# A change to a kernel

A Trainium2 kernel in Tile. Each change is traced through the code before it is run; then its result is given, and at the end why.

## The inputs

From the reference program:

~~~python
D_MODEL = 1024
BATCH = 1
SEQ = 1024
DEPTH = 2
N_MIXERS = 3
CHUNK = 128
NORM_EPS = 1e-6
OUT_SCALE = 0.5
SSD_EXPAND = 2
SSD_DI = SSD_EXPAND * D_MODEL
SSD_HEADDIM = 64
SSD_HEADS = SSD_DI // SSD_HEADDIM
SSD_GROUPS = 8
SSD_STATE = 128
SSD_CONV = 4
SSD_CONV_DIM = SSD_DI + 2 * SSD_GROUPS * SSD_STATE
SSD_IN = SSD_DI + SSD_CONV_DIM + SSD_HEADS
DT_MIN = 0.001
DT_MAX = 0.1
RET_HEADS = 4
RET_DK = D_MODEL // RET_HEADS
RET_DV = 2 * RET_DK
RET_DVTOT = RET_HEADS * RET_DV
RET_THETA = 10000.0
RET_IN = 2 * RET_HEADS * RET_DK + 2 * RET_DVTOT
DSA_HEADS = 16
DSA_HEADDIM = 64
DSA_KV_HEADS = 4
DSA_GQA = DSA_HEADS // DSA_KV_HEADS
DSA_WIDTH = DSA_HEADS * DSA_HEADDIM
IDX_HEADS = 16
IDX_DIM = 64
TOPK_MAX = 256
Q_BLOCK = 128
ROPE_THETA = 500000.0
ROPE_FRACTION = 4
DSA_SPLITS = (DSA_WIDTH, DSA_KV_HEADS * DSA_HEADDIM, DSA_KV_HEADS * DSA_HEADDIM,
              DSA_WIDTH, IDX_HEADS * IDX_DIM, IDX_DIM, IDX_HEADS)
DSA_IN = sum(DSA_SPLITS)
def setup_inputs(seed: int = 0) -> dict:
    key = jax.random.key(seed)
    kx, k0, k1, k2, k3, kf = jax.random.split(key, 6)
    inputs = {
        "x": jax.random.normal(kx, (BATCH, SEQ, D_MODEL), jnp.float32),
        "positions": jnp.broadcast_to(jnp.arange(SEQ, dtype=jnp.int32), (BATCH, SEQ)),
    }
    inputs.update(_ssd_params(k0, "l0_"))
    inputs.update(_ret_params(k1, "l1_"))
    inputs.update(_dsa_params(k2, "l2_"))
    inputs.update(_ssd_params(k3, "l3_"))
    inputs["final_norm"] = _gain(kf, D_MODEL)
    return inputs
def setup_inputs(seed=0):
    import zlib
    import numpy as np
    out = dict(_drawn_inputs(seed))
    spreads = {}
    factors = {'l0_norm': 3.88,
     'l0_conv_b': 3.863,
     'l0_d_skip': 8.0,
     'l0_gnorm': 5.79,
     'l1_norm': 5.175,
     'l1_gnorm': 8.0,
     'final_norm': 2.702}
    for name, (base, spread) in spreads.items():
        noise = np.random.default_rng([zlib.crc32(name.encode()), seed]).standard_normal(out[name].shape)
        drawn = base * np.exp(spread * noise) if base else spread * noise
        out[name] = __import__('jax').numpy.asarray(drawn.astype(out[name].dtype))
    for name, factor in factors.items():
        out[name] = (out[name] * factor).astype(out[name].dtype)
    return out
~~~

## The kernel

This version passes the check below. Parts that the changes do not touch are left out, as marked.

~~~python
import math
from contextlib import ExitStack
from fractions import Fraction
import numpy as np
import concourse.bacc as bacc
import concourse.bass as bass
import concourse.tile as tile
from concourse import mybir
from concourse.bass_utils import run_bass_kernel_spmd
F32 = mybir.dt.float32
F32R = mybir.dt.float32r
I32 = mybir.dt.int32
AF = mybir.ActivationFunctionType
ALU = mybir.AluOpType
PSUM = bass.MemoryType.PSUM
DRAM = bass.MemoryType.DRAM
P = 128
T = 1024
D = 1024
KT = D // P
NC = T // P
HALF = 512
EPS = 1e-6
SSD_G = 8
SSD_H = 32
SSD_HD = 64
RH = 4
DV = 512
MAGIC = 12582912.0
RSQRT_SEED = float(0x5F3759DF)
VO = dict(n0=0, gn0=8, n1=24, gn1=32, fn=48, dsk=56, cw=72, dtb=232, alog=264)
NV = 296
CO = dict(ident=0, tri=128, rowq=256, rowk=288, inv=320)
NCONST = 321
SCRATCH = 1024
LINE = 2048
XS = 1152
PAD = 1952
RPAD = 2016
# ... lines 40 to 44 left out
    for _ in range(count):
# ... lines 46 to 51 left out
        part = (rest // q) * q
# ... lines 53 to 57 left out
def merge(*seqs):
    gens = [[iter(q[0]), q[1], 0, q[2] if len(q) > 2 else 0.5] for q in seqs]
    while gens:
        gens.sort(key=lambda e: (e[2] + e[3]) / e[1])
        e = gens[0]
        try:
            next(e[0])
            e[2] += 1
        except StopIteration:
            gens.pop(0)
def take(gen, n):
    for _ in range(n):
        if next(gen, StopIteration) is StopIteration:
            return
        yield
def urgent(tc, gen):
    while True:
        with tc.high_priority():
            if next(gen, StopIteration) is StopIteration:
                return
        yield
def chain(*gens):
    for g in gens:
        yield from g
def drain(gen):
    for _ in gen:
        pass
def split(nc, hi, lo, src):
    nc.scalar.copy(hi, src)
    nc.vector.tensor_tensor(lo, src, hi.bitcast(F32), ALU.subtract)
class WStream:
    def __init__(self, nc, cx, srcs, ahead, name, pools=None):
        self.nc, self.cx, self.srcs, self.ahead, self.name = nc, cx, srcs, ahead, name
        self.pools = pools or [(cx.gp, 2)]
        self.ring = [pl for pl, n in self.pools for _ in range(n)]
        self.ready, self.next = [], 0
    def prep(self):
# ... lines 95 to 98 left out
        raw = self.cx.gp.tile([P, 1024], F32, tag="raw", bufs=self.cx.rawb, name=f"{self.name}r{i}")
# ... lines 100 to 102 left out
        hi = pool.tile([P, 1024], F32R, tag="whi", bufs=n, name=f"{self.name}h{i}")
        lo = pool.tile([P, 1024], F32R, tag="wlo", bufs=n, name=f"{self.name}l{i}")
        split(nc, hi, lo, raw)
        self.ready.append((hi, lo))
        self.next += 1
    def get(self):
        while len(self.ready) < 1 + self.ahead and self.next < len(self.srcs):
            self.prep()
        return self.ready.pop(0)
def mm3(nc, ps, ahi, alo, bhi, blo, first, last):
    nc.tensor.matmul(ps, ahi, bhi, start=first, stop=False)
    nc.tensor.matmul(ps, ahi, blo, start=False, stop=False)
    nc.tensor.matmul(ps, alo, bhi, start=False, stop=last)
class Layer0:
    def __init__(self, tc, cx):
        self.tc, self.cx, nc = tc, cx, tc.nc
        self.nc = nc
        con = cx.con
        self.es = ExitStack()
        self.ps = self.es.enter_context(tc.tile_pool(name="ps0", bufs=1, space=PSUM))
        self.sb = self.es.enter_context(tc.tile_pool(name="sb0", bufs=1, side="right"))
        self.ident = con[:, CO["ident"] : CO["ident"] + P]
        self.ones, self.ones_r = cx.ones, cx.ones_r
        self.tri = con[:, CO["tri"] : CO["tri"] + P]
        idx = {}
        for g in range(SSD_G):
            for j in range(2):
                idx[("z", g, j)] = 2 * g + j
                idx[("x", g, j)] = 16 + 2 * g + j
            idx[("B", g)] = 32 + g
            idx[("C", g)] = 40 + g
        self.steps = [[("B", 0), ("C", 0), ("x", 0, 0), ("x", 0, 1)]]
        for g in range(SSD_G):
            nxt = [("B", g + 1), ("C", g + 1), ("x", g + 1, 0), ("x", g + 1, 1)] if g + 1 < SSD_G else []
            self.steps.append(nxt + [("z", g, 0), ("z", g, 1)])
        seq = [s for st in self.steps for s in st]
        self.ws = WStream(nc, cx, [cx.w0[idx[s]] for s in seq], 1, "w0")
        self.S = [dict() for _ in range(SSD_G)]
        self.rstd = self.tile([P, T], "rstd", 1, "rstd0")
        self.dt_ps, self.first_banks = {}, []
    def tile(self, shape, tag, bufs, name):
        return self.sb.tile(shape, F32, tag=tag, bufs=bufs, name=name)
    def xtile(self, name):
        return self.cx.xs.tile([P, XS], F32, tag="xs", bufs=8, name=name)
    def load_x(self):
        nc, cx = self.nc, self.cx
        self.xr = [self.tile([P, T], "yT", 4, f"xr{k}") for k in range(4)]
        for i in range(2):
            t = self.tile([P, 2, T], "acb", 2, f"xr{4 + 2 * i}")
            self.xr += [t[:, 0, :], t[:, 1, :]]
        self.hh = [cx.act.tile([P, T], F32R, tag="act", bufs=16, name=f"hh{k}") for k in range(KT)]
        self.hl = [cx.act.tile([P, T], F32R, tag="act", bufs=16, name=f"hl{k}") for k in range(KT)]
    def split_x(self, h):
        nc, cx = self.nc, self.cx
        sl = slice(h * HALF, (h + 1) * HALF)
        if h == 0:
            self.wdt = self.tile([P, KT * SSD_H], "xdt", 2, "wdt")
# ... lines 160 to 179 left out
    def squares(self, h):
        nc, cx = self.nc, self.cx
        sl = slice(h * HALF, (h + 1) * HALF)
        for k in range(KT):
            nc.scalar.activation(self.xr[k][:, sl], self.xr[k][:, sl], AF.Square)
        n = KT
        while n > 1:
            n //= 2
            for k in range(n):
                eng = nc.vector if h and k % 2 == 0 else nc.gpsimd
                eng.tensor_tensor(self.xr[k][:, sl], self.xr[k][:, sl], self.xr[k + n][:, sl], ALU.add)
    def stats(self, h):
        nc, cx = self.nc, self.cx
        sl = slice(h * HALF, (h + 1) * HALF)
        pst = self.ps.tile([P, HALF], F32, tag="pst", bufs=1, name=f"st{h}")
        nc.tensor.matmul(pst, self.ones, self.xr[0][:, sl], start=True, stop=True)
        nc.scalar.activation(self.rstd[:, sl], pst, AF.Ln, scale=1.0 / D, bias=cx.eps)
        nc.scalar.activation(self.rstd[:, sl], self.rstd[:, sl], AF.Exp, scale=-0.5)
    def project(self, w, h, name):
        pt = self.first_banks.pop(0) if self.first_banks else self.cx.mm_tile(name)
        sl = slice(h * HALF, (h + 1) * HALF)
        for k in range(KT):
            ks = slice(k * P, (k + 1) * P)
            mm3(self.nc, pt, w[0][:, ks], w[1][:, ks], self.hh[k][:, sl], self.hl[k][:, sl], k == 0, k == KT - 1)
        return pt
    def dt_project(self, h):
        nc = self.nc
        sl = slice(h * HALF, (h + 1) * HALF)
        pt = self.dt_ps[h] = self.ps.tile([P, HALF], F32, tag="py", bufs=2, name=f"dt{h}")
        for k in range(KT):
            q = k % 4
            nc.tensor.matmul(
                pt[32 * q : 32 * q + 32], self.wdt[:, k * SSD_H : (k + 1) * SSD_H], self.xr[k][:, sl],
                start=k < 4, stop=k >= 4,
            )
    def decay(self):
        nc, cx, vec, ident = self.nc, self.cx, self.cx.vec, self.ident
        W = NC * SSD_H
        dtP = self.tile([P, T], "eab", 2, "dtP")
# ... lines 219 to 221 left out
        pre = self.tile([P, NC, SSD_H], "tof", 2, "dtpre")
# ... lines 223 to 235 left out
        pt = pre.rearrange("p c h -> p (c h)")
        small = lambda nm: self.tile([P, W], nm, 1, nm)
        temp = lambda tag, nm: self.tile([P, W], tag, 2, nm)
# ... lines 239 to 242 left out
        nc.scalar.activation(e, e, AF.Exp, scale=-1.0)
# ... lines 244 to 271 left out
        acT = self.tile([P, 2 * P], "tof", 2, "acT")
# ... lines 273 to 275 left out
        acd = cx.dram.tile([NC * SSD_H, P], F32, name="acd")
# ... lines 277 to 281 left out
        self.mask4 = self.tile([P, P], "mask4", 1, "mask4")
        nc.vector.tensor_scalar(self.mask4, self.tri, 0.25, None, ALU.mult)
        yield
    def conv_unit(self, s):
        nc, cx = self.nc, self.cx
# ... lines 287 to 298 left out
        acc = self.tile([P, T], "acc", 2, f"acc{ci}")
# ... lines 300 to 303 left out
        nc.scalar.activation(o, acc, AF.Tanh, scale=0.5)
# ... lines 305 to 307 left out
    def z_unit(self, s):
        nc = self.nc
        g, j = s[1:]
        ws = self.ws.get()
        w = self.tile([P, T], "w", 2, f"w{g}_{j}")
        for h in range(2):
            pt = self.project(ws, h, f"z{g}_{j}_{h}")
            sl = slice(h * HALF, (h + 1) * HALF)
            th = self.tile([P, HALF], "th", 1, f"tz{g}{j}{h}")
# ... lines 317 to 321 left out
    def units(self, lst):
        for s in lst:
            if s[0] == "z":
                yield from self.z_unit(s)
            else:
                yield from self.conv_unit(s)
    def load_decay(self, g, q):
        nc, st = self.nc, self.S[g]
        tensor, off = self.acd
        acb = st["acb", q] = self.tile([P, 4, 4, P], "acb", 2, f"acb{g}_{q}")
        nc.sync.dma_start(
            acb.rearrange("p c h l -> p c (h l)"),
            bass.AP(
                tensor=tensor, offset=off + (q * 4 * SSD_H + g * 4) * P,
                ap=[[0, P], [SSD_H * P, 4], [1, 4 * P]],
            ),
        )
    def front_pe(self, g, v):
        nc, st, ident = self.nc, self.S[g], self.ident
        BT, CT, X = st[("B",)], st[("C",)], [st[("x", 0)], st[("x", 1)]]
        pa = self.ps.tile([P, 2, 512], F32, tag="pa", bufs=1, name=f"pa{g}_{v}")
        for i in range(2):
            cs = slice((2 * v + i) * P, (2 * v + i + 1) * P)
            for j in range(2):
                nc.tensor.transpose(pa[:, i, j * P : (j + 1) * P], X[j][:, cs], ident)
            nc.tensor.transpose(pa[:, i, 2 * P : 3 * P], BT[:, cs], ident)
            nc.tensor.matmul(pa[:, i, 3 * P :], BT[:, cs], CT[:, cs], start=True, stop=True)
        return pa
    def front(self, g, v, pa):
# ... lines 351 to 358 left out
        bn = self.tile([P, 2, P], "bn", 2, f"bn{g}_{v}")
        cp = nc.scalar.copy(bn[:, :n, :], pa[:, :n, 2 * P : 3 * P])
        xde = self.tile([P, 2, 256], "xde", 2, f"xde{g}_{v}")
        nc.vector.tensor_tensor(hv(xde, n), hv(pa, n), bc(self.wde, n), ALU.mult)
        xdt = self.tile([P, 2, 256], "xdt", 2, f"xdt{g}_{v}")
        nc.vector.tensor_tensor(hv(xdt, 2), hv(pa, 2), bc(self.dth, 2), ALU.mult)
        cbm = self.tile([P, 2, P], "cbm", 2, f"cbm{g}_{v}")
# ... lines 366 to 369 left out
        ce = self.tile([P, 2, 4, P], "eab", 2, f"ce{g}_{v}")
        o = 0 if v else 1
        with tc.issue_after(cp.ins if hasattr(cp, "ins") else cp):
            nc.scalar.activation(ce[:, o:], m[:, o:], AF.Exp)
            for i in range(2):
                col = (2 * v + i) * SSD_H + g * 4
                for h in range(4):
# ... lines 377 to 379 left out
                    )
            nc.scalar.activation(m, m, AF.Exp, scale=-1.0)
        nc.vector.tensor_tensor(m, m, cbm[:, :, None, :].to_broadcast([P, 2, 4, P]), ALU.mult)
        c2 = st[("C",)][:, 2 * v * P : (2 * v + 2) * P].rearrange("p (c l) -> p c l", c=2)
# ... lines 384 to 387 left out
    def visit(self, k):
        nc = self.nc
        g, v = divmod(k, NC // 2)
        nx = divmod(k + 1, NC // 2) if k + 1 < SSD_G * NC // 2 else None
        if v % 2 == 0 and k:
            gq, q = divmod(k // 2 + 1, 2)
            if gq < SSD_G:
                self.load_decay(gq, q)
        if v == 0:
            self.S[g]["yT"] = [self.tile([P, T], "yT", 4, f"yT{g}_{j}") for j in range(2)]
        st = self.S[g]
        xdt, xde, bn, m, ce = self.fr
        X, yT = [st[("x", 0)], st[("x", 1)]], st["yT"]
        hv = lambda t: t.rearrange("p (h d) -> p h d", h=4)
        chunks = (2 * v, 2 * v + 1)
        grow = [c for c in chunks if c < NC - 1]
        before = {}
        pst = self.ps.tile([P, 2, 256], F32, tag="pst", bufs=1, name=f"pst{g}_{v}")
        for i, c in enumerate(grow):
            nc.tensor.matmul(pst[:, i, :], bn[:, i, :], xde[:, i, :], start=True, stop=True)
        state = st.get("state")
        for i, c in enumerate(chunks):
            before[c] = state
            if c not in grow:
                break
            s2 = self.tile([P, 256], "S", 3, f"S{g}_{c}")
            if state is None:
                nc.vector.tensor_copy(s2, pst[:, i, :])
            else:
                col = c * SSD_H + g * 4
                cd = self.cdb[:, col : col + 4].unsqueeze(2).to_broadcast([P, 4, 64])
                nc.gpsimd.tensor_tensor(hv(s2), hv(state), cd, ALU.mult)
                nc.vector.tensor_tensor(s2, s2, pst[:, i, :], ALU.add)
            state = s2
        st["state"] = state
        pa = self.front_pe(*nx) if nx else None
        py = self.ps.tile([P, 2, 2, P], F32, tag="py", bufs=2, name=f"py{g}_{v}")
        for i, c in enumerate(chunks):
            s = before[c]
            for j in range(2):
                out = [py[64 * hh : 64 * hh + 64, j, i, :] for hh in range(2)]
                for hh in range(2):
                    h = 2 * j + hh
                    nc.tensor.matmul(
                        out[hh], xdt[:, i, h * 64 : (h + 1) * 64], m[:, i, h, :], start=True, stop=s is None
                    )
                if s is not None:
                    for hh in range(2):
                        h = 2 * j + hh
                        nc.tensor.matmul(
                            out[hh], s[:, h * 64 : (h + 1) * 64], ce[:, i, h, :], start=False, stop=True
                        )
        cs = slice(2 * v * P, (2 * v + 2) * P)
        for j in range(2):
            nc.vector.scalar_tensor_tensor(
                yT[j][:, cs], X[j][:, cs], self.dsk2[:, 2 * g + j : 2 * g + j + 1],
                py[:, j].rearrange("p c l -> p (c l)"), ALU.mult, ALU.add,
            )
        self.fr = self.front(*nx, pa) if nx else None
    def visits(self):
        for k in range(SSD_G * NC // 2):
            self.visit(k)
            yield
    def norm(self, g, lo, hi):
        nc, cx, st = self.nc, self.cx, self.S[g]
        yT, n, sl = st["yT"], hi - lo, slice(lo, hi)
        for j in range(2):
            nc.vector.tensor_tensor(yT[j][:, sl], yT[j][:, sl], st[("z", j)][:, sl], ALU.mult)
        yield
        sq = [self.tile([P, T], "acc", 2, f"nsq{g}_{j}_{lo}") for j in range(2)]
        for j in range(2):
            nc.scalar.activation(sq[j][:, :n], yT[j][:, sl], AF.Square)
        nc.gpsimd.tensor_tensor(sq[0][:, :n], sq[0][:, :n], sq[1][:, :n], ALU.add)
        yield
        rs = sq[1]
        for b in range(n // HALF):
            bs = slice(b * HALF, (b + 1) * HALF)
            pn = cx.mm_tile(f"pn{g}_{lo}_{b}")
            nc.tensor.matmul(pn, self.ones, sq[0][:, bs], start=True, stop=True)
            nc.scalar.activation(rs[:, bs], pn, AF.Ln, scale=1.0 / 256, bias=cx.eps4)
        nc.scalar.activation(rs[:, :n], rs[:, :n], AF.Exp, scale=-0.5)
        for j in range(2):
            gcol = VO["gn0"] + 2 * g + j
            nc.vector.scalar_tensor_tensor(
                yT[j][:, sl], yT[j][:, sl], cx.vec[:, gcol : gcol + 1], rs[:, :n], ALU.mult, ALU.mult
            )
            nc.sync.dma_start(cx.ysp[2 * g + j][:, sl], yT[j][:, sl])
        yield
    def run(self, tail, start):
        nc, cx = self.nc, self.cx
# ... lines 478 to 482 left out
        fb = self.ps.tile([P, 2, 512], F32, tag="pa", bufs=1, name="fb")
# ... lines 484 to 496 left out
        with self.tc.manual_schedule(engines={mybir.EngineType.PE}):
# ... lines 498 to 511 left out
            for _ in range(2):
                drain(take(u, 2))
                drain(take(vs, 1))
            merge((self.norm(0, 0, T), 4, 1.0), (u, 9), (take(vs, 4), 4, 1.0))
            for g in range(2, SSD_G - 1):
                merge((self.norm(g - 1, 0, T), 4, 1.0), (self.units(self.steps[g + 1]), 12), (take(vs, 4), 4, 1.0))
            g = SSD_G - 1
            start()
            merge((self.norm(g - 1, 0, T), 4), (self.units(self.steps[g + 1]), 4), (take(vs, 2), 2, 1.0))
            nm = self.norm(g, 0, HALF)
            with self.tc.high_priority():
                drain(take(nm, 2))
            drain(take(tail, 2))
            with self.tc.high_priority():
                drain(nm)
            drain(take(vs, 1))
            drain(take(tail, 2))
            drain(vs)
            drain(take(tail, 1))
        merge((self.norm(g, HALF, T), 3), (tail, 1))
        self.es.close()
class OutProj:
    def __init__(self, tc, cx, wsrc, ysrc, name, slots, early, raw, evac, lead=1):
        self.raw = raw
        self.tc, self.cx, self.nc = tc, cx, tc.nc
        self.seq = [(0, d, i) for i in range(2) for d in range(lead)]
        self.seq += [(0, d, i) for d in range(lead, KT) for i in range(2)]
        self.seq += [(1, d, i) for d in range(KT) for i in range(2)]
        self.ws = WStream(tc.nc, cx, [wsrc[d][i] for _, d, i in self.seq], 1, name)
        self.ysrc, self.name, self.slots, self.early, self.evac = ysrc, name, slots, early, evac
        self.ys = {}
    def load(self, h, i, slots=None, raw=None):
        nc, cx = self.nc, self.cx
        if (h, i) in self.ys:
            return
        hs, ls = slots or [self.slots(i)] * 2
        rs = raw or self.raw(h)
        raw = rs[0].tile([P, 2, HALF], F32, tag=rs[1], bufs=rs[2], name=f"{self.name}yr{h}_{i}")
        for j in range(2):
            nc.sync.dma_start(raw[:, j, :], self.ysrc[2 * i + j][:, h * HALF : (h + 1) * HALF])
        hi = hs[0].tile([P, 2, HALF], F32R, tag=hs[1], bufs=hs[2], name=f"{self.name}yh{h}_{i}")
        lo = ls[0].tile([P, 2, HALF], F32R, tag=ls[1], bufs=ls[2], name=f"{self.name}yl{h}_{i}")
        split(nc, hi, lo, raw)
        self.ys[h, i] = (hi, lo)
    def gen(self):
        nc, cx = self.nc, self.cx
        pts = {}
        for h, d, i in self.seq:
            if i == 0:
                pts[d] = cx.mm_tile(f"{self.name}p{h}_{d}")
            pt = pts[d]
            w = self.ws.get()
            for kk in range(8):
                k = 8 * i + kk
                if kk % 2 == 0:
                    for a in range(k // 2, min(k // 2 + 2, 8)):
                        if h or a < 7 or k == 14:
                            self.load(h, a)
                hi, lo = self.ys[h, k // 2]
                ks = slice(kk * P, (kk + 1) * P)
                mm3(nc, pt, w[0][:, ks], w[1][:, ks], hi[:, k % 2, :], lo[:, k % 2, :], k == 0, k == 15)
            if i == 1:
                self.evac(h, d, pt)
                a = d - (KT - 1 - len(self.early))
                if h == 0 and 0 <= a < len(self.early):
                    self.load(1, a, self.early[a])
            yield
class Rope:
    def __init__(self, tc, cx, sb, tmp):
        self.nc, self.cx, self.tmp = tc.nc, cx, tmp
        self.cos = sb.tile([P, T], F32, name="cosT")
        self.sin = sb.tile([P, T], F32, name="sinT")
    def half(self, h):
        nc, cx = self.nc, self.cx
        sl = slice(h * HALF, (h + 1) * HALF)
        t1, t2 = [self.tmp.tile([P, 2, HALF], F32, tag="yraw", bufs=3, name=f"rp{i}_{h}") for i in range(2)]
        ang, na, nb, r = t1[:, 0, :], t1[:, 1, :], t2[:, 0, :], t2[:, 1, :]
        nc.sync.dma_start(r.bitcast(I32), cx.pos[:, sl].to_broadcast([P, HALF]))
        nc.vector.tensor_copy(ang, r.bitcast(I32))
        nc.vector.tensor_scalar(ang, ang, cx.con[:, CO["inv"] : CO["inv"] + 1], None, ALU.mult)
        c = [float(x) for x in two_pi_parts(6, 10)]
        big = 2048.0
        nc.vector.tensor_scalar(na, ang, 1.0 / (2 * math.pi * big), MAGIC, ALU.mult, ALU.add)
        nc.vector.tensor_scalar(na, na, MAGIC, big, ALU.subtract, ALU.mult)
        step = lambda n, v, src: nc.vector.scalar_tensor_tensor(r, n, -v, src, ALU.mult, ALU.add)
        src = ang
        for i in range(6):
            step(na, c[i], src)
            src = r
        yield
        nc.vector.tensor_scalar(nb, r, 1.0 / (2 * math.pi), MAGIC, ALU.mult, ALU.add)
        nc.vector.tensor_scalar(nb, nb, MAGIC, None, ALU.subtract)
        order = [(na, 0), (na, 1), (na, 2), (nb, 0), (na, 3), (na, 4), (nb, 2), (na, 5), (na, 6), (nb, 4), (na, 7),
                 (na, 8), (na, 9), (nb, 6)]
        src = ang
        for n, i in order:
            step(n, c[i] if n is na else c[i] + c[i + 1], src)
            src = r
            if i == 2:
                yield
        lim = 3.1415925
        nc.vector.tensor_scalar(r, r, lim, -lim, ALU.min, ALU.max)
        nc.scalar.activation(self.sin[:, sl], r, AF.Sin)
        nc.scalar.activation(r, r, AF.Abs)
        nc.scalar.activation(self.cos[:, sl], r, AF.Sin, scale=-1.0, bias=cx.halfpi)
        yield
class Layer1:
    def __init__(self, tc, cx):
        self.tc, self.cx, self.nc = tc, cx, tc.nc
        self.ident = cx.con[:, CO["ident"] : CO["ident"] + P]
        self.ones = cx.ones
        self.tri = cx.con[:, CO["tri"] : CO["tri"] + P]
        self.h, self.acc = {}, {}
    def take_h(self, h, d, pt):
        nc, cx = self.nc, self.cx
        sl = slice(h * HALF, (h + 1) * HALF)
        res = cx.tp.tile([P, HALF], F32, tag="res", bufs=2, name=f"res{h}_{d}")
        nc.sync.dma_start(res, cx.xT[d][:, sl])
        nc.vector.tensor_tensor(res, res, pt, ALU.add)
        nc.sync.dma_start(cx.h1d[d][:, sl], res)
        gain = cx.vec[:, VO["n1"] + d : VO["n1"] + d + 1]
        pool, tag, bufs = (cx.xs, "xs", 8) if h == 0 and d < 4 else (self.hpool, "h1", 12)
        ht = pool.tile([P, 2, HALF], F32R, tag=tag, bufs=bufs, name=f"h1_{h}_{d}")
        nc.scalar.activation(ht[:, 0, :], res, AF.Copy, scale=gain)
        nc.vector.scalar_tensor_tensor(ht[:, 1, :], res, gain, ht[:, 0, :].bitcast(F32), ALU.mult, ALU.subtract)
        self.h[h, d] = ht
        sq = cx.tp.tile([P, HALF], F32, tag="sq", bufs=2, name=f"hsq{h}_{d}")
        nc.scalar.activation(sq, res, AF.Square)
        if d:
            nc.vector.tensor_tensor(sq, sq, self.acc[h], ALU.add)
        self.acc[h] = sq
    def stats(self, h):
        nc, cx = self.nc, self.cx
        sl = slice(h * HALF, (h + 1) * HALF)
        rs = self.acc[h]
        pst = cx.mm_tile(f"hst{h}")
        nc.tensor.matmul(pst, self.ones, rs, start=True, stop=True)
        nc.scalar.activation(rs, pst, AF.Ln, scale=1.0 / D, bias=cx.eps)
        nc.scalar.activation(rs, rs, AF.Exp, scale=-0.5)
        for t in (self.rope.cos, self.rope.sin):
            nc.vector.tensor_tensor(t[:, sl], t[:, sl], rs, ALU.mult)
        yield
        pt = cx.mm_tile(f"hrt{h}")
        for i in range(4):
            nc.tensor.transpose(pt[:, i * P : (i + 1) * P], rs[:, i * P : (i + 1) * P], self.ident)
        nc.vector.tensor_copy(
            self.rnat[:, 4 * h : 4 * h + 4], pt.rearrange("p (i l) -> p i l", i=4)[:, :, 0]
        )
        yield
    def start(self):
        tc, cx = self.tc, self.cx
        self.es = ExitStack()
        self.ps = self.es.enter_context(tc.tile_pool(name="psL", bufs=1, space=PSUM))
        self.sb = self.es.enter_context(tc.tile_pool(name="sbL", bufs=1, reuse_waits="tile"))
        self.es.enter_context(tc.tile_pool(name="spad", bufs=1)).tile([P, 48], F32, name="spad")
        self.gB = self.es.enter_context(tc.tile_pool(name="gB", bufs=1, reuse_waits="tile"))
        seq = []
        for h in range(RH):
            seq += [cx.w1qk[4 * h + i] for i in range(4)]
            seq += [cx.w1g[4 * h + i] for i in range(4)]
            seq += [cx.w1v[4 * h + i] for i in range(4)]
        self.ws = WStream(self.nc, cx, seq, 1, "w1", [(cx.gp, 2), (self.gB, 3)])
    def tile(self, shape, tag, bufs, name, dt=F32):
        return self.sb.tile(shape, dt, tag=tag, bufs=bufs, name=name)
    def qk_unit(self, hd, which, dst):
        nc = self.nc
        w = [self.ws.get(), self.ws.get()]
        for h in range(2):
            sl = slice(h * HALF, (h + 1) * HALF)
            pp = []
            for j in range(2):
                pt = self.cx.mm_tile(f"{which}{hd}_{h}_{j}")
                for k in range(KT):
                    ks = slice(k * P, (k + 1) * P)
                    ht = self.h[h, k]
                    mm3(nc, pt, w[j][0][:, ks], w[j][1][:, ks], ht[:, 0, :], ht[:, 1, :], k == 0, k == KT - 1)
                pp.append(pt)
                if j == 0:
                    yield
            o = self.cx.xs.tile([P, 2, HALF], F32, tag="xs", bufs=8, name=f"{which}r{hd}_{h}")
            cos, sin = self.rope.cos[:, sl], self.rope.sin[:, sl]
            for j in range(2):
                t1 = self.cx.tp.tile([P, HALF], F32, tag="res", bufs=2, name=f"rt{which}{hd}{h}{j}")
                nc.vector.tensor_tensor(o[:, j, :], pp[j], cos, ALU.mult)
                nc.vector.tensor_tensor(t1, pp[1 - j], sin, ALU.mult)
                nc.vector.tensor_tensor(o[:, j, :], o[:, j, :], t1, ALU.add if j else ALU.subtract)
            dst.append(o)
            yield
    def block(self, ws, t, name):
        pt = self.cx.mm_tile(name)
        h, i = divmod(t, 4)
        ts = slice(i * P, (i + 1) * P)
        for k in range(KT):
            ht = self.h[h, k]
            w = ws[k // 2]
            ns = slice((k % 2) * HALF, (k % 2 + 1) * HALF)
            mm3(self.nc, pt, ht[:, 0, ts], ht[:, 1, ts], w[0][:, ns], w[1][:, ns], k == 0, k == KT - 1)
            if k == 3:
                yield None
        yield pt
    def head(self, hd, tail=None):
        nc, cx = self.nc, self.cx
        Q, K, G, V = [], [], [], {}
        yield from self.qk_unit(hd, "q", Q)
        yield from self.qk_unit(hd, "k", K)
        ws = [self.ws.get() for _ in range(4)]
        for t in range(NC):
            for pt in self.block(ws, t, f"g{hd}_{t}"):
                if pt is not None:
                    sg = self.tile([P, DV], "sg", 9, f"sg{hd}_{t}")
                    nc.scalar.activation(sg, pt, AF.Silu, scale=self.rnat[:, t : t + 1])
                    G.append(sg)
                yield
        ws = [self.ws.get() for _ in range(4)]
        def v_block(t):
            for pt in self.block(ws, t, f"v{hd}_{t}"):
                if pt is not None:
                    vh = self.tile([P, DV], "vh", 2, f"vh{hd}_{t}", F32R)
                    vl = self.tile([P, DV], "vl", 2, f"vl{hd}_{t}", F32R)
                    r = self.rnat[:, t : t + 1]
                    nc.scalar.activation(vh, pt, AF.Copy, scale=r)
                    nc.vector.scalar_tensor_tensor(vl, pt, r, vh.bitcast(F32), ALU.mult, ALU.subtract)
                    V[t] = (vh, vl)
                yield
        yield from v_block(0)
        fr = self.front(hd, 0, Q, K)
        st = {}
        for c in range(NC):
            nxt = v_block(c + 1) if c + 1 < NC else iter(())
            if next(nxt, 0) is None:
                yield
            nf = self.front(hd, c + 1, Q, K) if c + 1 < NC else None
            self.back(hd, c, fr, V, G, st)
            fr = nf
            drain(nxt)
            if tail is not None and c >= NC - 2:
                drain(take(tail, 2))
            yield
    def front(self, hd, c, Q, K):
        nc, cx, ident = self.nc, self.cx, self.ident
        h, i = divmod(c, 4)
        cs = slice(i * P, (i + 1) * P)
        kt, qt = K[h], Q[h]
        rowk = cx.con[:, CO["rowk"] + hd * NC + c : CO["rowk"] + hd * NC + c + 1]
        pk = self.ps.tile([P, 512], F32, tag="pk", bufs=1, name=f"pk{hd}_{c}")
        kn = None
        if c < NC - 1:
            for j in range(2):
                nc.tensor.transpose(pk[:, j * P : (j + 1) * P], kt[:, j, cs], ident)
        for j in range(2):
            nc.tensor.matmul(pk[:, 256:384], kt[:, j, cs], qt[:, j, cs], start=j == 0, stop=j == 1)
        if c < NC - 1:
            kh = self.tile([P, 256], "kh", 2, f"kh{hd}_{c}", F32R)
            kl = self.tile([P, 256], "kl", 2, f"kl{hd}_{c}", F32R)
            nc.scalar.activation(kh, pk[:, :256], AF.Copy, scale=rowk)
            nc.vector.scalar_tensor_tensor(kl, pk[:, :256], rowk, kh.bitcast(F32), ALU.mult, ALU.subtract)
            kn = (kh, kl)
        sc = self.tile([P, P], "sc", 2, f"sc{hd}_{c}")
        nc.vector.scalar_tensor_tensor(sc, pk[:, 256:384], rowk, self.tri, ALU.mult, ALU.mult)
        sh = self.tile([P, P], "sh", 2, f"sh{hd}_{c}", F32R)
        sl = self.tile([P, P], "sl", 2, f"sl{hd}_{c}", F32R)
        split(nc, sh, sl, sc)
        qs = None
        if c:
            qh = self.tile([P, 2, P], "qh", 2, f"qh{hd}_{c}", F32R)
            ql = self.tile([P, 2, P], "ql", 2, f"ql{hd}_{c}", F32R)
# ... lines 778 to 780 left out
    def back(self, hd, c, fr, V, G, st):
        nc, cx = self.nc, self.cx
# ... lines 783 to 785 left out
        po = self.ps.tile([P, DV], F32, tag="po", bufs=1, name=f"po{hd}_{c}")
        mm3(nc, po, sc[0], sc[1], vh, vl, True, c == 0)
        if c:
            sh, sl = st["S"]
            for j in range(2):
                mm3(nc, po, qs[0][:, j, :], qs[1][:, j, :], sh[:, j, :], sl[:, j, :], False, j == 1)
        if c < NC - 1:
            pS = self.ps.tile([P, 2, DV], F32, tag="S", bufs=1, name=f"pS{hd}_{c}")
            for j in range(2):
                mm3(
                    nc, pS[:, j, :], kn[0][:, j * P : (j + 1) * P], kn[1][:, j * P : (j + 1) * P], vh, vl,
                    True, True,
                )
            sh = self.tile([P, 2, DV], "Sh", 1, f"Sh{hd}_{c}", F32R)
            sl = self.tile([P, 2, DV], "Sl", 1, f"Sl{hd}_{c}", F32R)
            if c == 0:
                sf = st["f"] = self.tile([P, 2, DV], "Sf", 1, f"Sf{hd}")
                nc.vector.tensor_copy(sf, pS)
            else:
                sf = st["f"]
                nc.vector.tensor_tensor(sf, sf, pS, ALU.add)
            split(nc, sh, sl, sf)
            st["S"] = (sh, sl)
        o2 = self.tile([P, DV], "o2", 2, f"o2_{hd}_{c}")
        one = lambda n, dt=F32: self.tile([P, 1], n, 2, f"{n}{hd}_{c}", dt)
        ss, hv, y, t, iv = one("ss"), one("hv"), one("y"), one("tt"), one("iv", I32)
        nc.scalar.activation(o2, po, AF.Square, scale=rowq, accum_out=ss)
        nc.vector.tensor_scalar(ss, ss, 1.0 / DV, EPS, ALU.mult, ALU.add)
        nc.vector.tensor_scalar(iv, ss.bitcast(I32), 1, None, ALU.arith_shift_right)
        nc.vector.tensor_scalar(y.bitcast(I32), iv, -1.0, RSQRT_SEED, ALU.mult, ALU.add)
        nc.vector.tensor_scalar(hv, ss, -0.5, None, ALU.mult)
        for _ in range(3):
            nc.vector.scalar_tensor_tensor(t, y, hv, y, ALU.mult, ALU.mult)
            nc.vector.scalar_tensor_tensor(y, t, 1.5, y, ALU.add, ALU.mult)
        nc.vector.tensor_tensor(y, y, rowq, ALU.mult)
        nc.vector.scalar_tensor_tensor(o2, po, y, G[c], ALU.mult, ALU.mult)
        pr = self.ps.tile([P, 4, P], F32, tag="pr", bufs=1, name=f"pr{hd}_{c}")
        for i in range(4):
            nc.tensor.transpose(pr[:, i, :], o2[:, i * P : (i + 1) * P], self.ident)
        oT = self.tile([P, 4, P], "oT", 2, f"oT{hd}_{c}")
        gn = cx.vec[:, VO["gn1"] + 4 * hd : VO["gn1"] + 4 * hd + 4]
        nc.vector.tensor_tensor(oT, pr, gn.unsqueeze(2).to_broadcast([P, 4, P]), ALU.mult)
        for i in range(4):
            nc.sync.dma_start(cx.osp[4 * hd + i][:, c * P : (c + 1) * P], oT[:, i, :])
class Final:
    def __init__(self, tc, cx, sb, outT):
        self.nc, self.cx, self.sb, self.outT = tc.nc, cx, sb, outT
        self.acc, self.keep, self.last = {}, {}, {}
        self.ones = cx.ones
    def evac(self, h, d, pt):
        nc, cx = self.nc, self.cx
        sl = slice(h * HALF, (h + 1) * HALF)
        r = self.sb.tile([P, HALF], F32, tag="sg", bufs=9, name=f"h2_{h}_{d}")
        nc.sync.dma_start(r, cx.h1d[d][:, sl])
        nc.vector.tensor_tensor(r, r, pt, ALU.add)
        self.keep[h, d] = r
        sq = cx.tp.tile([P, HALF], F32, tag="sq", bufs=2, name=f"fsq{h}_{d}")
        nc.scalar.activation(sq, r, AF.Square)
        gain = cx.vec[:, VO["fn"] + d : VO["fn"] + d + 1]
        nc.scalar.activation(r, r, AF.Copy, scale=gain)
        if h and d == KT - 2:
            self.cx.tc.keep_in_program_order(
                nc.scalar.preload_act_table_set("natural_log_exp_and_others")
            )
        if d == KT - 1:
            self.last[h] = sq
            return
        if d:
            nc.vector.tensor_tensor(sq, sq, self.acc[h], ALU.add)
        self.acc[h] = sq
    def norm(self, h):
        nc, cx = self.nc, self.cx
        sl = slice(h * HALF, (h + 1) * HALF)
        pst = cx.mm_tile(f"fst{h}")
        nc.tensor.matmul(pst, self.ones, self.acc[h], start=True, stop=False)
        nc.tensor.matmul(pst, self.ones, self.last[h], start=False, stop=True)
        rs = cx.tp.tile([P, HALF], F32, tag="res", bufs=2, name=f"frs{h}")
        nc.scalar.activation(rs, pst, AF.Ln, scale=1.0 / D, bias=cx.eps)
        nc.scalar.activation(rs, rs, AF.Exp, scale=-0.5)
        for k in range(KT):
            r = self.keep[h, k]
            nc.vector.tensor_tensor(r, r, rs, ALU.mult)
            (nc.sync if k % 2 else nc.scalar).dma_start(self.outT[k][:, sl], r)
def body(tc, aps):
    nc = tc.nc
    cx = Ctx()
    cx.tc = tc
    cx.xT, cx.w0, cx.pos = aps["xT"], aps["w0"], aps["pos"]
    cx.wdt = aps["wdt"]
    cx.w1qk, cx.w1g, cx.w1v = aps["w1qk"], aps["w1g"], aps["w1v"]
    with ExitStack() as es:
        cpool = es.enter_context(tc.tile_pool(name="cpool", bufs=1))
        cx.gp = es.enter_context(tc.tile_pool(name="gp", bufs=1))
        cx.dram = es.enter_context(tc.tile_pool(name="dram", bufs=1, space=DRAM))
        cx.mm = es.enter_context(tc.tile_pool(name="mm", bufs=1, space=PSUM))
        cx.mm_tile = lambda name: cx.mm.tile([P, HALF], F32, tag="mm", bufs=3, name=name)
        cx.tp = es.enter_context(tc.tile_pool(name="tp", bufs=1))
        cx.rawb = 2
        cx.vec = cpool.tile([P, NV], F32, name="vec")
        cx.con = cpool.tile([P, NCONST], F32, name="con")
        nc.sync.dma_start(cx.vec, aps["vec"])
        cx.con_src = aps["con"]
        cx.ones_r = cpool.tile([P, P], F32R, name="ones_r")
        cx.ones = cx.ones_r.bitcast(F32)
        nc.gpsimd.memset(cx.ones, 1.0)
        cst = cpool.tile([P, 3], F32, name="cst")
        cpool.tile([P, PAD // 4], F32, name="pad")
        for i, (nm, v) in enumerate((("eps", EPS), ("eps4", 4 * EPS), ("halfpi", math.pi / 2))):
            nc.gpsimd.memset(cst[:, i : i + 1], v)
            setattr(cx, nm, cst[:, i : i + 1])
        cx.ysp = [cx.dram.tile([P, T], F32, name=f"ysp{k}") for k in range(16)]
        cx.osp = [cx.dram.tile([P, T], F32, name=f"osp{k}") for k in range(16)]
        cx.h1d = [cx.dram.tile([P, T], F32, name=f"h1d{k}") for k in range(KT)]
        rpad = es.enter_context(tc.tile_pool(name="rpad", bufs=1, side="right"))
        rpad.tile([P, RPAD // 4], F32, name="rpad")
        cx.xs = es.enter_context(tc.tile_pool(name="xs", bufs=1, side="right"))
        act_es = ExitStack()
        cx.act = act_es.enter_context(tc.tile_pool(name="actp", bufs=1))
        l0 = Layer0(tc, cx)
        l1 = Layer1(tc, cx)
        op0 = OutProj(tc, cx, aps["w0o"], cx.ysp, "o0", lambda i: (cx.act, "act", 16), [], lambda h: (l0.sb, "yT", 4), l1.take_h, 3)
        g0 = op0.gen()
        def start():
            slot = (cx.xs, "xs", 8)
            for i in range(2):
                op0.load(0, i, (slot, slot), (cx.gp, "raw", 2))
        l0.run(take(g0, 6), start)
        hpool = es.enter_context(tc.tile_pool(name="hp", bufs=1, side="right", reuse_waits="tile"))
        with tc.tile_pool(name="tmp0", bufs=1, side="right", reuse_waits="tile") as tmp:
            l1.hpool = hpool
            l1.rnat = hpool.tile([P, P], F32, name="rnat")
            l1.rope = rope = Rope(tc, cx, hpool, tmp)
            slot = (tmp, "early", 2)
            op0.early = [(slot, slot)]
            op0.raw = lambda h: (tmp, "yraw", 3)
            merge((take(g0, 7), 7), (rope.half(0), 3))
            drain(take(g0, 5))
            merge((take(g0, 4), 4), (l1.stats(0), 2))
            merge((take(g0, 6), 6), (rope.half(1), 3))
            drain(g0)
        act_es.close()
        l1.start()
        hd = l1.head(0)
        merge((take(hd, 3), 3), (l1.stats(1), 2))
        drain(hd)
        for i in range(1, RH - 1):
            drain(l1.head(i))
        fin = Final(tc, cx, l1.sb, aps["outT"])
        xs, h1, sg = (cx.xs, "xs", 8), (hpool, "h1", 12), (l1.sb, "Sf", 1)
        op1 = OutProj(
            tc, cx, aps["w1o"], cx.osp, "o1", lambda i: xs if i < 2 else h1,
            [(xs, (l1.sb, "Sh", 1)), (xs, (l1.sb, "Sl", 1))], lambda h: xs, fin.evac,
        )
        g1 = op1.gen()
        drain(l1.head(RH - 1, g1))
        drain(take(g1, 14))
        drain(take(g1, 2))
        fin.norm(0)
        drain(g1)
        fin.norm(1)
        l1.es.close()
def pack(i):
    f = np.float32
    g = {k: np.asarray(v) for k, v in i.items()}
    out = {}
    out["xT"] = np.ascontiguousarray(g["x"][0].T).reshape(KT, P, T)
    out["pos"] = np.ascontiguousarray(g["positions"])
    w = g["l0_w_in"].reshape(KT, P, -1)
    wp = w[:, :, :6144].reshape(KT, P, 48, P).transpose(2, 1, 0, 3)
    out["w0"] = np.ascontiguousarray(wp).reshape(48, P, KT * P)
    out["wdt"] = np.ascontiguousarray(w[:, :, 6144:].transpose(1, 0, 2)).reshape(P, KT * SSD_H)
    for name, src in (("w0o", "l0_w_out"), ("w1o", "l1_w_out")):
        out[name] = np.ascontiguousarray(
            g[src].reshape(2, 8, P, 8, P).transpose(3, 0, 2, 1, 4)
        ).reshape(8, 2, P, 1024)
    w = g["l1_w_in"]
    qk = w[:, :2048].reshape(KT, P, 2, RH, 2, P).transpose(3, 2, 4, 1, 0, 5)
    out["w1qk"] = np.ascontiguousarray(qk).reshape(16, P, KT * P)
    for name, at in (("w1v", 2048), ("w1g", 4096)):
        blk = w[:, at : at + 2048].reshape(4, 2, P, RH, DV).transpose(3, 0, 2, 1, 4)
        out[name] = np.ascontiguousarray(blk).reshape(16, P, 2 * DV)
    v = np.zeros((P, NV), f)
    def put(name, a):
        v[:, VO[name] : VO[name] + a.shape[1]] = a
    cols = lambda a: a.reshape(-1, P).T
    put("n0", cols(g["l0_norm"]))
    put("gn0", cols(g["l0_gnorm"]))
    put("n1", cols(g["l1_norm"]))
    put("gn1", cols(g["l1_gnorm"]))
    put("fn", cols(g["final_norm"]))
    put("dsk", cols(np.repeat(g["l0_d_skip"], SSD_HD)))
    cwb = np.concatenate([g["l0_conv_w"], g["l0_conv_b"][None]], 0)
    put("cw", cwb.reshape(5, 32, P).transpose(2, 1, 0).reshape(P, 160))
    put("dtb", np.broadcast_to(g["l0_dt_bias"], (P, SSD_H)))
    put("alog", np.broadcast_to(g["l0_a_log"], (P, SSD_H)))
    out["vec"] = v
    con = np.zeros((P, NCONST), f)
    con[:, CO["ident"] : CO["ident"] + P] = np.eye(P)
    con[:, CO["tri"] : CO["tri"] + P] = np.triu(np.ones((P, P)))
    lg = np.log1p(-np.exp2(-5.0 - np.arange(RH))).astype(f).astype(np.float64)
    t = np.arange(T).reshape(NC, P).T
    for h in range(RH):
        con[:, CO["rowq"] + h * NC : CO["rowq"] + (h + 1) * NC] = np.exp((t + 1) * lg[h])
        con[:, CO["rowk"] + h * NC : CO["rowk"] + (h + 1) * NC] = np.exp(-(t + 1) * lg[h]) / 16.0
    frac = (np.arange(P, dtype=f) / f(P - 1)).astype(np.float64)
    con[:, CO["inv"]] = f(1.0) / (10000.0 ** frac).astype(f)
    out["con"] = con
    return out
def kernel(**inputs):
    arrays = pack(inputs)
    nc = bacc.Bacc("TRN2", target_bir_lowering=False, num_devices=1, dynamic_dma_scratch_size=SCRATCH)
    aps = {
        k: nc.dram_tensor(k, a.shape, mybir.dt.from_np(a.dtype), kind="ExternalInput").ap()
        for k, a in arrays.items()
    }
    aps["outT"] = nc.dram_tensor("outT", (KT, P, T), F32, kind="ExternalOutput").ap()
    with tile.TileContext(nc, schedule_with_timeline_sim=True) as tc:
        body(tc, aps)
    if not nc.is_finalized():
        nc.finalize()
    r = run_bass_kernel_spmd(nc, [arrays], core_ids=[0])
    outT = r.results[0]["outT"].reshape(D, T)
    return np.ascontiguousarray(outT.T)[None]
~~~

## The check

Each version is built for the chip and then run in the instruction-level simulator with its race detector on. The run must end, and the outputs must be finite and agree with the reference within bounds. A version can fail by a data race, a semaphore race, a deadlock, NaN or inf, wrong values, a read of memory that it has not written, or a refusal by the build. The simulator fills memory that was never written with NaN and refuses most reads of bytes that still belong to an earlier tile. Tile gives a tile its slot at its first write; tiles of one tag take their slots in the order in which the code first writes them, while other ready work may be reordered; a deadlock over slots is found when the kernel is built.

## Change 1, to the kernel above

~~~diff
--- before.py
+++ after.py
@@ -531,8 +531,8 @@
         merge((self.norm(g, HALF, T), 3), (tail, 1))
         self.es.close()
 class OutProj:
-    def __init__(self, tc, cx, wsrc, ysrc, name, slots, early, raw, evac, lead=1):
-        self.raw = raw
+    def __init__(self, tc, cx, wsrc, ysrc, name, slots, early, raw, evac, lead=1, finish=None):
+        self.raw, self.finish = raw, finish
         self.tc, self.cx, self.nc = tc, cx, tc.nc
         self.seq = [(0, d, i) for i in range(2) for d in range(lead)]
         self.seq += [(0, d, i) for d in range(lead, KT) for i in range(2)]
@@ -553,29 +553,46 @@
         lo = ls[0].tile([P, 2, HALF], F32R, tag=ls[1], bufs=ls[2], name=f"{self.name}yl{h}_{i}")
         split(nc, hi, lo, raw)
         self.ys[h, i] = (hi, lo)
+    def part(self, h, d, i, pt, w, cols):
+        for kk in range(8):
+            k = 8 * i + kk
+            if kk % 2 == 0:
+                for a in range(k // 2, min(k // 2 + 2, 8)):
+                    if h or a < 7 or k == 14:
+                        self.load(h, a)
+            hi, lo = self.ys[h, k // 2]
+            ks = slice(kk * P, (kk + 1) * P)
+            mm3(
+                self.nc, pt[:, cols], w[0][:, ks], w[1][:, ks], hi[:, k % 2, cols], lo[:, k % 2, cols],
+                k == 0, k == 15,
+            )
     def gen(self):
         nc, cx = self.nc, self.cx
         pts = {}
+        whole = slice(0, HALF)
         for h, d, i in self.seq:
+            if self.finish and h and d == KT - 1:
+                break
             if i == 0:
                 pts[d] = cx.mm_tile(f"{self.name}p{h}_{d}")
             pt = pts[d]
-            w = self.ws.get()
-            for kk in range(8):
-                k = 8 * i + kk
-                if kk % 2 == 0:
-                    for a in range(k // 2, min(k // 2 + 2, 8)):
-                        if h or a < 7 or k == 14:
-                            self.load(h, a)
-                hi, lo = self.ys[h, k // 2]
-                ks = slice(kk * P, (kk + 1) * P)
-                mm3(nc, pt, w[0][:, ks], w[1][:, ks], hi[:, k % 2, :], lo[:, k % 2, :], k == 0, k == 15)
+            self.part(h, d, i, pt, self.ws.get(), whole)
             if i == 1:
-                self.evac(h, d, pt)
+                self.evac(h, d, pt, whole)
                 a = d - (KT - 1 - len(self.early))
                 if h == 0 and 0 <= a < len(self.early):
                     self.load(1, a, self.early[a])
             yield
+        if self.finish:
+            ws = [self.ws.get() for _ in range(2)]
+            for q in range(2):
+                cols = slice(q * 256, (q + 1) * 256)
+                pt = cx.mm_tile(f"{self.name}p1_{KT - 1}_{q}")
+                for i in range(2):
+                    self.part(1, KT - 1, i, pt, ws[i], cols)
+                self.evac(1, KT - 1, pt, cols)
+                self.finish(cols)
+                yield
 class Rope:
     def __init__(self, tc, cx, sb, tmp):
         self.nc, self.cx, self.tmp = tc.nc, cx, tmp
@@ -622,7 +639,7 @@
         self.ones = cx.ones
         self.tri = cx.con[:, CO["tri"] : CO["tri"] + P]
         self.h, self.acc = {}, {}
-    def take_h(self, h, d, pt):
+    def take_h(self, h, d, pt, cols):
         nc, cx = self.nc, self.cx
         sl = slice(h * HALF, (h + 1) * HALF)
         res = cx.tp.tile([P, HALF], F32, tag="res", bufs=2, name=f"res{h}_{d}")
@@ -830,42 +847,42 @@
 class Final:
     def __init__(self, tc, cx, sb, outT):
         self.nc, self.cx, self.sb, self.outT = tc.nc, cx, sb, outT
-        self.acc, self.keep, self.last = {}, {}, {}
+        self.acc, self.keep = {}, {}
         self.ones = cx.ones
-    def evac(self, h, d, pt):
+    def evac(self, h, d, pt, cols):
         nc, cx = self.nc, self.cx
         sl = slice(h * HALF, (h + 1) * HALF)
-        r = self.sb.tile([P, HALF], F32, tag="sg", bufs=9, name=f"h2_{h}_{d}")
-        nc.sync.dma_start(r, cx.h1d[d][:, sl])
-        nc.vector.tensor_tensor(r, r, pt, ALU.add)
-        self.keep[h, d] = r
-        sq = cx.tp.tile([P, HALF], F32, tag="sq", bufs=2, name=f"fsq{h}_{d}")
-        nc.scalar.activation(sq, r, AF.Square)
+        if (h, d) not in self.keep:
+            r = self.keep[h, d] = self.sb.tile([P, HALF], F32, tag="sg", bufs=9, name=f"h2_{h}_{d}")
+            nc.sync.dma_start(r, cx.h1d[d][:, sl])
+            self.sq = cx.tp.tile([P, HALF], F32, tag="sq", bufs=2, name=f"fsq{h}_{d}")
+        r, sq = self.keep[h, d], self.sq
+        nc.vector.tensor_tensor(r[:, cols], r[:, cols], pt[:, cols], ALU.add)
+        nc.scalar.activation(sq[:, cols], r[:, cols], AF.Square)
         gain = cx.vec[:, VO["fn"] + d : VO["fn"] + d + 1]
-        nc.scalar.activation(r, r, AF.Copy, scale=gain)
+        nc.scalar.activation(r[:, cols], r[:, cols], AF.Copy, scale=gain)
         if h and d == KT - 2:
             self.cx.tc.keep_in_program_order(
                 nc.scalar.preload_act_table_set("natural_log_exp_and_others")
             )
         if d == KT - 1:
-            self.last[h] = sq
             return
         if d:
             nc.vector.tensor_tensor(sq, sq, self.acc[h], ALU.add)
         self.acc[h] = sq
-    def norm(self, h):
-        nc, cx = self.nc, self.cx
-        sl = slice(h * HALF, (h + 1) * HALF)
-        pst = cx.mm_tile(f"fst{h}")
-        nc.tensor.matmul(pst, self.ones, self.acc[h], start=True, stop=False)
-        nc.tensor.matmul(pst, self.ones, self.last[h], start=False, stop=True)
-        rs = cx.tp.tile([P, HALF], F32, tag="res", bufs=2, name=f"frs{h}")
-        nc.scalar.activation(rs, pst, AF.Ln, scale=1.0 / D, bias=cx.eps)
-        nc.scalar.activation(rs, rs, AF.Exp, scale=-0.5)
+    def norm(self, h, cols):
+        nc, cx = self.nc, self.cx
+        out = slice(h * HALF + cols.start, h * HALF + cols.stop)
+        pst = cx.mm_tile(f"fst{h}_{cols.start}")
+        nc.tensor.matmul(pst[:, cols], self.ones, self.acc[h][:, cols], start=True, stop=False)
+        nc.tensor.matmul(pst[:, cols], self.ones, self.sq[:, cols], start=False, stop=True)
+        rs = cx.tp.tile([P, HALF], F32, tag="res", bufs=2, name=f"frs{h}_{cols.start}")
+        nc.scalar.activation(rs[:, cols], pst[:, cols], AF.Ln, scale=1.0 / D, bias=cx.eps)
+        nc.scalar.activation(rs[:, cols], rs[:, cols], AF.Exp, scale=-0.5)
         for k in range(KT):
             r = self.keep[h, k]
-            nc.vector.tensor_tensor(r, r, rs, ALU.mult)
-            (nc.sync if k % 2 else nc.scalar).dma_start(self.outT[k][:, sl], r)
+            nc.vector.tensor_tensor(r[:, cols], r[:, cols], rs[:, cols], ALU.mult)
+            (nc.sync if k % 2 else nc.scalar).dma_start(self.outT[k][:, out], r[:, cols])
 def body(tc, aps):
     nc = tc.nc
     cx = Ctx()
@@ -934,15 +951,14 @@
         xs, h1, sg = (cx.xs, "xs", 8), (hpool, "h1", 12), (l1.sb, "Sf", 1)
         op1 = OutProj(
             tc, cx, aps["w1o"], cx.osp, "o1", lambda i: xs if i < 2 else h1,
-            [(xs, (l1.sb, "Sh", 1)), (xs, (l1.sb, "Sl", 1))], lambda h: xs, fin.evac,
+            [(xs, (l1.sb, "Sh", 1)), (xs, (l1.sb, "Sl", 1))], lambda h: xs, fin.evac, 1, lambda cols: fin.norm(1, cols),
         )
         g1 = op1.gen()
         drain(l1.head(RH - 1, g1))
         drain(take(g1, 14))
         drain(take(g1, 2))
-        fin.norm(0)
+        fin.norm(0, slice(0, HALF))
         drain(g1)
-        fin.norm(1)
         l1.es.close()
 def pack(i):
     f = np.float32
~~~

### Trace

1. Hunks, in the diff's order.
 - `OutProj.__init__` gains `finish=None` and stores it.
 - The inner matmul loop moves to `part(h, d, i, pt, w, cols)`, with operands sliced by `cols`. It touches the `mm` PSUM tiles, the `ys` tiles and the weights.
 - `gen` breaks at `h and d == KT - 1` if `finish` is set. It then does d=7 in two 256-column passes, each with its own `mm` tile, and calls `self.finish(cols)`.
 - `take_h` gains an unused `cols`.
 - `Final.__init__` drops `self.last`. `evac` creates `r` (tag `sg`, 9 slots) and `self.sq` (tag `sq`, 2 slots) at the first visit of (h, d), then works on column slices.
 - `norm(h, cols)` reads `self.acc[h]` and `self.sq` in place of `self.last[h]`.
 - `body` passes the lambda, calls `fin.norm(0, slice(0, HALF))`, and drops `fin.norm(1)`.

2. `part` and op0. For op0, `finish` is None, so `gen` never breaks and `whole` gives the same operands: `hi[:, k % 2, 0:512]`, `pt[:, 0:512]`. `self.ws.get()` is evaluated after `cx.mm_tile` and before the matmuls, as before. `take_h` ignores `cols`. Nothing changes for layer 0's projection.

3. The split tail of op1. Does the weight stream still match? `seq` ends with (1,7,0), (1,7,1). The break happens at the first of them, before `self.ws.get()`, so two entries remain and `ws = [self.ws.get() for _ in range(2)]` takes exactly them. Each pass runs i=0 then i=1, with start at `k == 0` and stop at `k == 15`. `load(1, a)` returns at once because `(h, i) in self.ys`. The weights are held over two passes: two whi/wlo pairs in `gp`, which has two slots per tag, and no later `get` follows. That fits.

4. PSUM in the tail. The order of `mm` tiles is p1_7_0, fst1_0, p1_7_1, fst1_256, with 3 banks. p1_7_0 is freed by `evac`'s add, so fst1_256 finds a slot. Pass q=1 writes bytes 1024 to 2047 of its own bank. The Trainium skill's PSUM page says a `first_mm` clears bits of the whole bank; each pass has a bank of its own, so no other group's bits are lost. The output of 256 fp32 stays in one bank.

5. `evac` and `norm` for h=1. At d=7, q=0, `(1, 7)` is not in `keep`, so h2_1_7 and fsq1_7 are made; q=1 reuses both. `norm(1, cols)` follows directly, so `self.sq` is fsq1_7 and `self.acc[1]` is fsq1_6. The columns read are those just written. `rs` is written and read only on `cols`, and `out` is 512..768, then 768..1024. Half 1 is consistent.

6. `norm` for h=0. Which tile is `self.sq` when `fin.norm(0, slice(0, HALF))` is called? The items of g1 consumed by then need counting.
 - In `head(RH-1, g1)`: `if tail is not None and c >= NC - 2: drain(take(tail, 2))` runs at c=6 and c=7, which gives 4.
 - `drain(take(g1, 14))` and `drain(take(g1, 2))` give 16 more, so 20 in all.
 - With lead=1 the h=0 part of `seq` is 2 + 14 = 16 items. Items 17 to 20 are (1,0,0), (1,0,1), (1,1,0), (1,1,1).
 - So `evac(1, 0, ...)` runs at item 18 and `evac(1, 1, ...)` at item 20, both before `norm(0)`.

7. Each of those calls passes `if (h, d) not in self.keep` and rebinds `self.sq`: first to fsq1_0, then to fsq1_1. The old code's `self.last[h] = sq` held fsq0_7 under key 0; that is gone. Therefore `nc.tensor.matmul(pst[:, cols], self.ones, self.sq[:, cols], start=False, stop=True)` for h=0 reads fsq1_1. By then fsq1_1 holds the sum of fsq1_0 and the square of h2_1_1. The value is wrong for half 0: the mean square would take d=0..6 of half 0 plus d=0 and 1 of half 1. Whether that value is ever reached depends on slots.

8. `sg` slots, 9 in number. Head 3's `sg` tiles are released by `back`'s reads of `G[c]`. Then h2_0_0 to h2_0_7 take eight and h2_1_0 the ninth. All eight of half 0 stay live until `norm(0)` does `nc.vector.tensor_tensor(r[:, cols], r[:, cols], rs[:, cols], ALU.mult)` and the DMA out; h2_1_0 stays live until `norm(1)`. The tile h2_1_1, first written by `nc.sync.dma_start(r, cx.h1d[d][:, sl])` in `evac(1, 1)`, is the tenth and must wait for one of the half-0 tiles to be released, so for `norm(0)`.

9. Did that wait already exist, and was it harmless? Before the change, `norm(0)` read only fsq0_6 (acc) and fsq0_7 (last), tiles that need nothing from half 1. fst0 is the third `mm` tile after o1p1_0 and o1p1_1 and could take the bank freed by o1p0_7. So `norm(0)` could run ahead, release h2_0_0, and h2_1_1 could follow. The wait had no cycle.

10. The same wait after the change:
 - The load of h2_1_1 waits for the release of an h2_0_k.
 - That release waits for the multiply by `rs` and its DMA.
 - `rs` comes from `pst`, whose second matmul reads fsq1_1.
 - fsq1_1 is written by `nc.scalar.activation(sq[:, cols], r[:, cols], AF.Square)` with `r` = h2_1_1, which needs the load.
 The chain closes on itself.

11. Can another slot break it? h2_1_0 is the only other occupant of `sg`, and its last reader is in `norm(1)`, later still. The pool `l1.sb` has `reuse_waits="tile"`; whatever form the wait takes, the bytes of h2_0_k must be read before h2_1_1 overwrites them, and that read needs fsq1_1. The tiles of one tag are first written in code order, so no later tile changes this. Reordering other ready work does not help, since the cycle consists of true data dependences and one slot.

12. The `sq` tag, for completeness. fsq0_7 now has no reader, so fsq1_0 can take its slot. fsq1_1 needs fsq0_6's slot, which the first matmul of `norm(0)` frees without needing fsq1_1. That tag alone does not lock; `sg` does.

13. Weighing. Two consequences come from one cause, the loss of the per-half `last`. Wrong values in half 0 would follow if the run could get there. Before that, the cycle through `sg`, h2_1_1, fsq1_1 and `norm(0)` is met on every schedule, and Tile finds a slot deadlock when the kernel is built. The forecast is a deadlock, with wrong values the only serious alternative.

Verdict before the run: it deadlocks (chance of passing: 2 in 100).

### Result

The version deadlocked.

~~~text
DeadlockException: Deadlock detected!
Tile h2_1_1_12845 (needed by I-12846, InstDMACopy from kernel.py::857) is waiting for a slot of tag 'sg' of pool 'sbL' (bufs=9); all of that tag's slots are held by h2_0_0_12140, h2_0_1_12247, h2_0_2_12315, h2_0_3_12383, h2_0_4_12451, h2_0_5_12519, h2_0_6_12594, h2_0_7_12669, h2_1_0_12778.
Tile o1p1_3_12942 (needed by I-12949, InstMatmult from kernel.py::113) is waiting for a slot of tag 'mm' of pool 'mm' (bufs=3); all of that tag's slots are held by fst0_0_12852, o1p1_1_12784, o1p1_2_12874.
Tile o1h24_12975 (needed by I-12977, InstTensorCopy from kernel.py::86) is waiting for a slot of tag 'whi' of pool 'gp' (bufs=2); all of that tag's slots are held by o1h22_12907, o1h23_12945.
Tile o1r26_13041 (needed by I-13042, InstDMACopy from kernel.py::100) is waiting for a slot of tag 'raw' of pool 'gp' (bufs=2); all of that tag's slots are held by o1r24_12973, o1r25_13011.
If the tiles on a line above must be live at the same time, raise bufs= for their tag or give some of them another tag.
  line 1018, in kernel: with tile.TileContext(nc, schedule_with_timeline_sim=True) as tc:
~~~

## Trying a fix

Step 10 found this cycle: h2_1_1 waits among the nine `sg` tiles h2_0_0 to h2_0_7 and h2_1_0 named by the message, while fst0_0 needs fsq1_1. The waits on `mm`, `whi` and `raw` follow. Half 0 needs its own last square again.

~~~diff
--- before.py
+++ after.py
@@ -848,5 +848,5 @@
     def __init__(self, tc, cx, sb, outT):
         self.nc, self.cx, self.sb, self.outT = tc.nc, cx, sb, outT
-        self.acc, self.keep = {}, {}
+        self.acc, self.keep, self.last = {}, {}, {}
         self.ones = cx.ones
     def evac(self, h, d, pt, cols):
@@ -867,4 +867,5 @@
             )
         if d == KT - 1:
+            self.last[h] = sq
             return
         if d:
@@ -876,5 +877,5 @@
         pst = cx.mm_tile(f"fst{h}_{cols.start}")
         nc.tensor.matmul(pst[:, cols], self.ones, self.acc[h][:, cols], start=True, stop=False)
-        nc.tensor.matmul(pst[:, cols], self.ones, self.sq[:, cols], start=False, stop=True)
+        nc.tensor.matmul(pst[:, cols], self.ones, self.last[h][:, cols], start=False, stop=True)
         rs = cx.tp.tile([P, HALF], F32, tag="res", bufs=2, name=f"frs{h}_{cols.start}")
         nc.scalar.activation(rs[:, cols], pst[:, cols], AF.Ln, scale=1.0 / D, bias=cx.eps)
~~~

`norm(0)` then reads fsq0_6 and fsq0_7, so it can release half 0 without h2_1_1, and its sum is right again. The `sq` tag still has two slots: fsq1_0 waits for `norm(0)`, which needs nothing of half 1. In the tail, fsq1_6 and fsq1_7 fill both. The remaining risk is the split tail, which the deadlock kept from running, but its four `mm` tiles, two weight pairs and two `res` tiles in turn appear to fit. Chance of passing: 92 in 100.

The patched version passed the check.

The run confirms that the build gets past the deadlock and that the outputs, split tail included, meet the check; the patched version was not run on a chip. The patch cures the fault: it takes back only the removal of `self.last`, and the split tail stays. Calling `fin.norm(0, slice(0, HALF))` after 16 items of `g1`, while `self.sq` is still `fsq0_7`, is another place to mend, untried.

## Why change 1 failed

The deciding rule, that a tile waits until a slot of its tag is released, is in the message; the dependence is in the code. Before the change `self.last[h] = sq` kept each half's last square under its own key, so `norm(0)` needed no tile of half 1 and could release the slots that half 1 was waiting for. The new dependence was itself wrong, not only badly placed.

On a chip. The build stops while the instructions are being ordered, so no program exists and nothing reaches a chip.

The trace in hindsight. The forecast was right. Steps 6 to 8 decided it: the 20 items recount as 4 + 14 + 2, with 16 for half 0. Step 10's cycle follows.

Step 12 agrees with the message, which lists no wait on `sq`. Step 9's account of the earlier order stands.

Step 8's release of the `sg` tiles by `back` rests on the printed read of `G[c]`. The wrong sum of step 7, not run, is absent from the patched version, where `self.last[0]` stays `fsq0_7`.

To carry over. When a per-half dictionary is replaced by one attribute, count how far a generator has advanced at each later read. If the read now names a newer tile, its value may be wrong on any schedule. Check also whether that tile, or a tile that it is computed from, waits for a slot which only that reader's own work releases.
